# Final residual add of three token tiles moved from a VectorE pass over reloaded rows to an accumulating DMA into the output, with the closing ScalarE/VectorE/GpSimd handshake reworked

A Trainium2 kernel in raw Bass, reviewed for correctness before it was run.

## The reference

~~~python
import jax, jax.numpy as jnp
from jax import lax
import numpy as np
D_MODEL = 2048
BATCH = 1
SEQ = 512
DEPTH = 1
D_MIX = D_MODEL
D_LRU = D_MIX // 2
N_LRU_BLOCKS = 16
LRU_BLOCK = D_LRU // N_LRU_BLOCKS
CONV_WIDTH = 4
LRU_C = 8.0
D_ATT = D_MIX - D_LRU
ATT_HEAD_DIM = 128
N_ATT_HEADS = D_ATT // ATT_HEAD_DIM
Q_BLOCK = 128
D_FF = 4 * D_MODEL
N_MOD = 6
EPS = 1e-6
D_IN_PROJ = 2 * D_LRU + 3 * D_ATT + N_ATT_HEADS
kernel_name = "hymba_rglru_fox_sandwich_adaln"
def rms_norm(x, g):
    xf = x.astype(jnp.float32)
    y = xf * lax.rsqrt(jnp.mean(jnp.square(xf), axis=-1, keepdims=True) + EPS)
    return (y * g.astype(jnp.float32)).astype(x.dtype)
def modulate(h, shift, scale):
    return h * (1 + scale[:, None, :]) + shift[:, None, :]
def causal_depthwise_conv(u, w, b):
    C = u.shape[-1]
    out = lax.conv_general_dilated(
        u, w[:, None, :], window_strides=(1,), padding=[(CONV_WIDTH - 1, 0)],
        dimension_numbers=("NWC", "WIO", "NWC"), feature_group_count=C)
    return out + b
def rg_lru(xc, w_rg, b_rg, w_ig, b_ig, lam):
    B, S, C = xc.shape
    xb = xc.reshape(B, S, N_LRU_BLOCKS, LRU_BLOCK)
    r = jax.nn.sigmoid(jnp.einsum("bsni,nij->bsnj", xb, w_rg).reshape(B, S, C) + b_rg)
    i = jax.nn.sigmoid(jnp.einsum("bsni,nij->bsnj", xb, w_ig).reshape(B, S, C) + b_ig)
    log_a = -LRU_C * r.astype(jnp.float32) * jax.nn.softplus(-lam.astype(jnp.float32))
    a = jnp.exp(log_a)
    mult = jnp.sqrt(-jnp.expm1(2.0 * log_a))
    bx = mult * (i * xc).astype(jnp.float32)
    def combine(left, right):
        a1, b1 = left
        a2, b2 = right
        return a1 * a2, a2 * b1 + b2
    _, h = lax.associative_scan(combine, (a, bx), axis=1)
    return h.astype(xc.dtype)
def fox_attention(q, k, v, log_f):
    B, S, H, Dh = q.shape
    n_blocks = S // Q_BLOCK
    F = jnp.cumsum(log_f, axis=1).transpose(0, 2, 1)
    qb = q.reshape(B, n_blocks, Q_BLOCK, H, Dh).transpose(1, 0, 2, 3, 4)
    Fq = F.reshape(B, H, n_blocks, Q_BLOCK).transpose(2, 0, 1, 3)
    key_pos = jnp.arange(S)
    scale = Dh ** -0.5
    def attend_block(args):
        qi, Fi, blk = args
        s = jnp.einsum("bqhd,bkhd->bhqk", qi, k, preferred_element_type=jnp.float32) * scale
        bias = Fi[..., :, None] - F[..., None, :]
        q_pos = blk * Q_BLOCK + jnp.arange(Q_BLOCK)
        causal = key_pos[None, :] <= q_pos[:, None]
        logits = jnp.where(causal, s + bias, -jnp.inf)
        p = jax.nn.softmax(logits, axis=-1)
        return jnp.einsum("bhqk,bkhd->bqhd", p.astype(v.dtype), v)
    out = lax.map(attend_block, (qb, Fq, jnp.arange(n_blocks)))
    return out.transpose(1, 0, 2, 3, 4).reshape(B, S, H, Dh)
def setup_inputs(seed: int = 0) -> dict:
    key = jax.random.key(seed)
    ks = jax.random.split(key, 24)
    L, D = DEPTH, D_MODEL
    nrm = jax.random.normal
    def gain(k, n):
        return 1.0 + 0.05 * nrm(k, (L, n), jnp.float32)
    a0 = jax.random.uniform(ks[12], (L, D_LRU), jnp.float32, minval=0.9, maxval=0.999)
    return {
        "x": nrm(ks[0], (BATCH, SEQ, D), jnp.float32),
        "c": nrm(ks[1], (BATCH, D), jnp.float32),
        "w_ada": 0.5 * nrm(ks[2], (L, D, N_MOD * D), jnp.float32) * D ** -0.5,
        "b_ada": 0.01 * nrm(ks[3], (L, N_MOD * D), jnp.float32),
        "g_pre_mix": gain(ks[4], D),
        "g_post_mix": gain(ks[5], D),
        "g_pre_mlp": gain(ks[6], D),
        "g_post_mlp": gain(ks[7], D),
        "w_in": nrm(ks[8], (L, D, D_IN_PROJ), jnp.float32) * D ** -0.5,
        "conv_w": nrm(ks[9], (L, CONV_WIDTH, D_LRU), jnp.float32) * CONV_WIDTH ** -0.5,
        "conv_b": 0.01 * nrm(ks[10], (L, D_LRU), jnp.float32),
        "w_rg": nrm(ks[11], (L, N_LRU_BLOCKS, LRU_BLOCK, LRU_BLOCK), jnp.float32) * LRU_BLOCK ** -0.5,
        "b_rg": 0.01 * nrm(ks[13], (L, D_LRU), jnp.float32),
        "w_ig": nrm(ks[14], (L, N_LRU_BLOCKS, LRU_BLOCK, LRU_BLOCK), jnp.float32) * LRU_BLOCK ** -0.5,
        "b_ig": 0.01 * nrm(ks[15], (L, D_LRU), jnp.float32),
        "lru_lambda": jnp.log(a0) - jnp.log1p(-a0),
        "b_forget": jax.random.uniform(ks[16], (L, N_ATT_HEADS), jnp.float32, minval=1.0, maxval=4.0),
        "g_lru_out": gain(ks[17], D_LRU),
        "g_att_out": gain(ks[18], D_ATT),
        "w_out": nrm(ks[19], (L, D_MIX, D), jnp.float32) * D_MIX ** -0.5,
        "w_ff1": nrm(ks[20], (L, D, D_FF), jnp.float32) * D ** -0.5,
        "w_ff2": nrm(ks[21], (L, D_FF, D), jnp.float32) * D_FF ** -0.5,
    }
def reference(x, c, w_ada, b_ada, g_pre_mix, g_post_mix, g_pre_mlp, g_post_mlp, w_in, conv_w, conv_b,
              w_rg, b_rg, w_ig, b_ig, lru_lambda, b_forget, g_lru_out, g_att_out, w_out, w_ff1, w_ff2):
    B, S, _ = x.shape
    c_act = jax.nn.silu(c)
    split_at = [D_LRU, 2 * D_LRU, 2 * D_LRU + D_ATT, 2 * D_LRU + 2 * D_ATT, 2 * D_LRU + 3 * D_ATT]
    for l in range(DEPTH):
        mod = c_act @ w_ada[l] + b_ada[l]
        sh1, sc1, gt1, sh2, sc2, gt2 = jnp.split(mod, N_MOD, axis=-1)
        h = modulate(rms_norm(x, g_pre_mix[l]), sh1, sc1)
        proj = h @ w_in[l]
        u_lru, u_gate, q, k, v, f_logit = jnp.split(proj, split_at, axis=-1)
        xc = causal_depthwise_conv(u_lru, conv_w[l], conv_b[l])
        y_lru = rg_lru(xc, w_rg[l], b_rg[l], w_ig[l], b_ig[l], lru_lambda[l]) * jax.nn.gelu(u_gate)
        q = q.reshape(B, S, N_ATT_HEADS, ATT_HEAD_DIM)
        k = k.reshape(B, S, N_ATT_HEADS, ATT_HEAD_DIM)
        v = v.reshape(B, S, N_ATT_HEADS, ATT_HEAD_DIM)
        log_f = jax.nn.log_sigmoid((f_logit + b_forget[l]).astype(jnp.float32))
        y_att = fox_attention(q, k, v, log_f).reshape(B, S, D_ATT)
        y = jnp.concatenate([rms_norm(y_lru, g_lru_out[l]), rms_norm(y_att, g_att_out[l])], axis=-1) @ w_out[l]
        x = x + gt1[:, None, :] * rms_norm(y, g_post_mix[l])
        h = modulate(rms_norm(x, g_pre_mlp[l]), sh2, sc2)
        y = jnp.square(jax.nn.relu(h @ w_ff1[l])) @ w_ff2[l]
        x = x + gt2[:, None, :] * rms_norm(y, g_post_mlp[l])
    return x
_drawn_inputs = setup_inputs
def setup_inputs(seed=0):
    import zlib
    import numpy as np
    out = dict(_drawn_inputs(seed))
    spreads = {}
    factors = {'b_ada': 3.546,
     'g_pre_mix': 3.179,
     'g_post_mix': 3.594,
     'g_pre_mlp': 3.634,
     'g_post_mlp': 3.89,
     'conv_b': 8.0,
     'b_rg': 57.955,
     'b_ig': 48.554,
     'g_lru_out': 5.506,
     'g_att_out': 5.555}
    for name, (base, spread) in spreads.items():
        noise = np.random.default_rng([zlib.crc32(name.encode()), seed]).standard_normal(out[name].shape)
        drawn = base * np.exp(spread * noise) if base else spread * noise
        out[name] = __import__('jax').numpy.asarray(drawn.astype(out[name].dtype))
    for name, factor in factors.items():
        out[name] = (out[name] * factor).astype(out[name].dtype)
    return out
~~~

## The kernel before

This version passed the check below.

Parts that the change does not touch are left out, as marked.

~~~python
from contextlib import ExitStack
import concourse.bass as bass
from concourse import mybir
F32 = mybir.dt.float32
F32R = mybir.dt.float32r
ALU = mybir.AluOpType
ACT = mybir.ActivationFunctionType
AX = mybir.AxisListType.X
P = 128
EPS = 1e-6
LRU_C = 8.0
MASKED = -1e30
RING = 4
COLS = 512
LAG = 3
def hybrid_layer(nc, x, c, w_ada, b_ada, g_pre_mix, g_post_mix, g_pre_mlp, g_post_mlp, w_in, conv_w, conv_b,
                 w_rg, b_rg, w_ig, b_ig, lru_lambda, b_forget, g_lru_out, g_att_out, w_out, w_ff1, w_ff2, out):
    S, D = x.shape[1], x.shape[2]
    D_LRU, D_ATT, D_FF = conv_b.shape[1], g_att_out.shape[1], w_ff1.shape[2]
    HEADS = b_forget.shape[1]
    DH = D_ATT // HEADS
    CW = conv_w.shape[1]
    LB = w_rg.shape[2]
    KT = D // P
    NT = S // P
    CT = D_LRU // P
    CHUNKS = 16
    FF = D_FF // CHUNKS
    FT = FF // P
# ... lines 30 to 33 left out
    PASSES = [(4, 0, 2), (5, 2, 4), (None, 4, 8)]
    FIRST_UNITS, P_UNIT, Q_UNIT, BACK_UNIT = [], {}, {}, {}
# ... lines 36 to 45 left out
    DONE_PAIRS = {gi: j1 for gi, _, j1 in PASSES if gi is not None}
    V_FROM = [DONE_PAIRS.get(gi, 0) for gi in range(8)]
    START = [8 * gi - sum(V_FROM[:gi]) for gi in range(9)]
    U_LAST = len(FIRST_UNITS)
    U_PROJ = U_LAST + 2
    U_ATT = U_PROJ + START[8]
    U_OUT = U_ATT + HEADS
    U_MLP = U_OUT + 24
    REST = [(2, 0), (0, 1), (1, 1), (2, 1), (3, 0), (3, 1)]
    def ada_after(n):
        u = n - U_OUT
        return (U_PROJ <= n) + (U_PROJ + 22 <= n < U_PROJ + 45) + (3 <= u < 23 and u % 4 != 2)
    stream, main_pos, ada_pos, ada_of = [], {}, {}, {}
    for n in range(U_MLP):
# ... lines 60 to 62 left out
        for _ in range(ada_after(n)):
            a = len(ada_pos)
            ada_of[n].append(a)
            ada_pos[a] = len(stream)
            stream.append(("ada", a))
    POS_MLP = len(stream)
    assert len(ada_pos) == 16 * 8
    HALVES = KT
    PRODUCTS = 14
    W_BEFORE = [1, 1, 1, 1, 1, 1, 1, 1, 1, 1, 2, 2, 2, 0]
    W_MADE = {1: 2, 3: 3, 5: 4, 7: 5, 9: 6, 10: 7, 11: 8, 13: 9}
    assert sum(W_BEFORE) == HALVES
    A11, S_1, S_2, S_4, S_3, A12, A22 = range(7)
    SUM_OF = {1: 1, 2: 2, 4: 3, 6: 4}
    READS_BEFORE = [0, 1, 2, 3, 4, 6, 7]
    LAST = CHUNKS - 1
    LAST_ORDER = (0, 3, 1, 2)
    LAST_COLS = (0, 2, 1, 3)
    SUMS_AT = {14: 0, 20: 1, 26: 2, 28: 3, 33: 4, 36: 5, 40: 6, 45: 7, 52: 8, 57: 9}
    SUMS_IN = {0: 0, 1: 4, 2: 0, 3: 1, 4: 4, 5: 5, 6: 0, 7: 1, 8: 5, 9: 7}
    ADA_COL = [base * D + g * COLS for base in (4, 2, 3, 5) for g in range(4)]
    COLUMNS = {cg: i for i, cg in enumerate((0, 1, 2, 3, 8, 9, 10, 11))}
    ROWS = {cg: i for i, cg in enumerate((4, 5, 6, 7, 12, 13, 14, 15))}
    def width(n):
        return 3 * P if n < U_LAST and FIRST_UNITS[n][0] is None else COLS
    def place(pos):
        return pos % RING, 16 * (pos // RING + 1)
    def unit(n):
        return (*place(main_pos[n]), n % RING)
    def lo_count(n):
        return n + 1
    with ExitStack() as ctx:
        def sb(name, shape, dt=F32):
            return ctx.enter_context(nc.sbuf_tensor(name, shape, dt))
        def sem(name):
            return ctx.enter_context(nc.semaphore(name))
        def overlay(*specs):
            with ExitStack() as phase:
                return [phase.enter_context(nc.sbuf_tensor(n, s, d)) for n, s, d in specs]
# ... lines 102 to 121 left out
        G_PRE_MIX, G_PRE_MLP, CONVW, CONVB, B_RG, B_IG, LAMBDA, G_LRU, G_ATT = 0, 16, 32, 64, 72, 80, 88, 96, 104
# ... lines 123 to 150 left out
        def h_sum_of(kt):
            return x_tok[:, kt // 4, kt % 4 * COLS:(kt % 4 + 1) * COLS]
        def tile_cols(rows, t, part):
            return rows[:, t, :].rearrange("p (s r c) -> p s r c", s=2, r=2)[:, :, part, :]
        def rest(t, r):
# ... lines 156 to 159 left out
        with ExitStack() as whole:
            banks = [whole.enter_context(nc.psum_tensor(f"bank{b}", [P, COLS], F32)) for b in range(8)]
        pairs = [ctx.enter_context(nc.psum_tensor(f"pair{b}", [P, 2, COLS], F32)) for b in range(4)]
        SET_P, SET_Q = banks[:4], banks[4:]
        f_scr = nc.dram_tensor("f_scratch", [HEADS, S], F32, kind="Internal").ap()
        k_scr = nc.dram_tensor("k_scratch", [2 * 4, P, S], F32, kind="Internal").ap()
        x1_scr = nc.dram_tensor("x1_scratch", [S, D], F32, kind="Internal").ap()
        gate_scr = nc.dram_tensor("gate_scratch", [2, D], F32, kind="Internal").ap()
# ... lines 168 to 204 left out
        half_copied, y_sum, y_sq, y_gated = (sem(n) for n in ("half_copied", "y_sum", "y_sq", "y_gated"))
        mix_std, mix_sum, fin_sum = sem("mix_std"), sem("mix_sum"), sem("fin_sum")
        gw_zero = sem("gw_zero")
        xr_in = [sem(f"xr_in{t}") for t in range(NT)]
        x1_done, x1_ssq, x1_sum, x1_std, x1diag_ready, x1_stored = (
            sem(n) for n in ("x1_done", "x1_ssq", "x1_sum", "x1_std", "x1diag_ready", "x1_stored"))
        x1t_done, x1t_act, x1t_dve, rstd_spread, h2_hi_ready, h2_scaled, h2_lo_ready = (
            sem(n) for n in ("x1t_done", "x1t_act", "x1t_dve", "rstd_spread", "h2_hi_ready", "h2_scaled", "h2_lo_ready"))
        mix_tile, out_tile = sem("mix_tile"), sem("out_tile")
        w1_in = [sem(f"w1_in{i}") for i in range(2)]
        w2_in = [sem(f"w2_in{i}") for i in range(4)]
        w1_hi, w1_lo, w1_used = sem("w1_hi"), sem("w1_lo"), sem("w1_used")
        w1_first_lo = sem("w1_first_lo")
        first_half = sem("first_half")
        w2_sum, w2_hi, w2_lo, product_done, product_read = (
            sem(n) for n in ("w2_sum", "w2_hi", "w2_lo", "product_done", "product_read"))
        relu_done, u_done, u_sum, op_hi_ready, op_lo_ready = (
            sem(n) for n in ("relu_done", "u_done", "u_sum", "op_hi_ready", "op_lo_ready"))
        y2_zero, unit_done, y2_done = sem("y2_zero"), sem("unit_done"), sem("y2_done")
        gate_stored, g1_in, g2_in = sem("gate_stored"), sem("g1_in"), sem("g2_in")
        x1r_in = sem("x1r_in")
        f_ssq, y2_gated, fin_std, out_ready, stored = (sem(n) for n in ("f_ssq", "y2_gated", "fin_std", "out_ready", "stored"))
        XS, XR, RL, RA, YS, YR, X1S, X1R_, FS, FR, NM, ES, X1H = 0, 4, 8, 12, 16, 32, 40, 44, 48, 64, 72, 80, 84
        TURNED = [(0, 0), (0, 1), (0, 2), (0, 3), (1, 0), (1, 1), (1, 2), (2, 0), (2, 1), (2, 2), (2, 3), (3, 0),
                  (3, 1), (3, 2), (1, 3), (3, 3)]
        BY_ACT = [(0, 0), (0, 1), (0, 2), (0, 3), (2, 0), (2, 1), (2, 2), (3, 1), (3, 2), (1, 3), (3, 3)]
        BY_DVE = [(1, 0), (3, 0), (2, 3), (1, 1), (1, 2)]
        def turn_bank(t, g):
            if t % 2 == 0:
                return SET_P[g]
            return {(1, 3): SET_Q[1], (3, 3): SET_Q[0]}.get((t, g), SET_Q[g])
        def turned_wait(engine, t, g):
            if (t, g) in BY_ACT:
                engine.wait_ge(x1t_act, BY_ACT.index((t, g)) + 1)
            else:
                engine.wait_ge(x1t_dve, BY_DVE.index((t, g)) + 1)
        def turned_x1(t, g):
            return (x1T[:, 4 * g:4 * g + 4, t * P:(t + 1) * P], turn_bank(t, g)[:, :].rearrange("p (k n) -> p k n", n=P))
        def col(base, i=0, n=1):
            return vcol[:, base + i:base + i + n]
        w_ff23 = w_ff22.rearrange("(c f) n -> c f n", f=FF)
# ... lines 246 to 249 left out
        SCORE_AT = {3: (banks[4], 0), 2: (banks[5], 0), 0: (banks[5], 3 * P), 1: (banks[6], 0)}
        LP_AT = [0, P, 3 * P, 6 * P]
        PT_PSUM = {0: (banks[4], 0), 1: (banks[5], 0), 3: (banks[5], 3 * P), 2: (banks[6], 0)}
        PT_AT = {0: 0, 1: 4 * P, 3: 7 * P, 2: 8 * P}
        @block.sync
        def _(sp):
# ... lines 256 to 304 left out
            def load(pos):
# ... lines 306 to 316 left out
                dst = raw[:, slot, 0:cells].rearrange("p (k n) -> p k n", k=src.shape[1])
                sp.dma_start(dst, src).then_inc(raw_in[slot], 16)
            def start_quarter(j, q):
                i = 4 * j + q
# ... lines 321 to 324 left out
                for part, base in enumerate((D, 0)):
                    src = w_ada2[:, base + j * 256:base + (j + 1) * 256].rearrange("(p k) n -> p k n", p=P)
                    sp.dma_start(gst[q][:, :, part, :], src[:, 4 * q:4 * q + 4]).then_inc(gst_in[q], 16)
            for t in range(NT):
                sp.dma_start(x_tok[:, t], x2[t * P:(t + 1) * P, :]).then_inc(x_in[t], 16)
# ... lines 330 to 379 left out
                if w1_next:
                    w1_free(9)
                    load_w1((ck, 2), 1)
                sp.wait_ge(w2_sum, of((ck, 0), 8, 8))
                load_w2((ck, 1), 0, 3)
                if w1_next:
                    for j in (2, 3):
                        w1_free(8 + j)
                        load_w1((ck, 2), j)
                    sp.wait_ge(w2_sum, of((ck, 1), 8, 1))
                    load_w2((ck, 1), 1, 0)
            iteration(0)
            with sp.Fori(1, CHUNKS - 2) as ck:
                iteration(ck)
            iteration(CHUNKS - 2, w1_next=False)
            for e, which in enumerate(LAST_ORDER):
                sp.wait_ge(w2_lo, LAST * PRODUCTS + e + 1)
                load_w2((LAST, 0), 1, which)
            for t in range(NT):
                for part in range(2):
                    sp.wait_ge(out_ready, 2 * t + part + 1)
                    dst = out2[t * P:(t + 1) * P, :].rearrange("p (s r c) -> p s r c", s=2, r=2)[:, :, part, :]
                    sp.dma_start(dst, tile_cols(x1r, t, part)).then_inc(stored, 16)
            sp.wait_ge(stored, 16 * 2 * NT)
        @block.tensor
        def _(pe):
            def unit_ready(n):
                pe.wait_ge(lo_ready, lo_count(n))
            def w_tile(slot, k, width=COLS):
                return (w_hi[:, slot, k * width:(k + 1) * width], w_lo[:, slot, k * width:(k + 1) * width])
            def feature_major(bank_of, w, act_hi, act_lo, kt, n_kt, blocks=range(4), first=0):
                hi, lo = w
                for m in blocks:
                    b, cols = bank_of[m], slice(m * P, (m + 1) * P)
                    pe.matmul(b[:, :], lo[:, cols], act_hi[:, kt, :], start=(kt == first), stop=False)
                    pe.matmul(b[:, :], hi[:, cols], act_lo[:, kt, :], start=False, stop=False)
                    last = pe.matmul(b[:, :], hi[:, cols], act_hi[:, kt, :], start=False, stop=(kt == n_kt - 1))
                return last
            def token_major(bank_of, w, act_hi, act_lo, kt, n_kt, tiles=range(NT)):
                hi, lo = w
                for t in tiles:
                    b, tok = bank_of[t], slice(t * P, (t + 1) * P)
# ... lines 422 to 514 left out
            GATES_AFTER = {U_PROJ: [0], U_PROJ + 1: [1], U_PROJ + 2: [2], U_PROJ + 3: [3], U_PROJ + 5: [4, 5], U_PROJ + 7: [6, 7]}
# ... lines 516 to 604 left out
            SUMS_READ = {1: (mod_read, 8 + 7), 2: (mod_read, 8 + 8), 3: (gate_ready, 5), 4: (gate_ready, 6), 5: (gate_ready, 7)}
# ... lines 606 to 778 left out
        def _(act):
# ... lines 780 to 784 left out
            def hi_part(n):
# ... lines 786 to 789 left out
                cells = slice(0, 2 * width(n))
                act.activation(w_hi[:, s, cells], raw[:, slot, cells], ACT.Copy).then_inc(hi_ready, 1)
            act.dma_start(cc[:, 0, :], c.rearrange("b (p k) -> (b p) k", p=P)).then_inc(c_in, 16)
            act.wait_ge(c_in, 16)
            act.activation(cc[:, 1, :], cc[:, 0, :], ACT.Exp, scale=-1.0).then_inc(c_exp, 1)
            def row_rms(t):
                act.wait_ge(x_in[t], 16)
# ... lines 797 to 800 left out
                act.activation(stat[:, XR + t:XR + t + 1], stat[:, XS + t:XS + t + 1], ACT.Sqrt, bias=eps[:, :],
                               scale=1.0 / D).then_inc(x_std, 1)
            def copy_turned(t):
                for g in range(4):
                    act.wait_ge(xt_done, 4 * t + g + 1)
                    act.activation(xnT[:, 4 * g:4 * g + 4, t * P:(t + 1) * P],
                                   banks[4 * (t % 2) + g][:, :].rearrange("p (k n) -> p k n", n=P), ACT.Copy).then_inc(xt_copied, 1)
            act.wait_ge(const_ready, 3)
            for t in range(NT):
# ... lines 810 to 812 left out
            act.wait_ge(vec_turned, 1)
            act.activation(vcol[:, :], banks[7][:, 0:112], ACT.Copy).then_inc(vcol_ready, 1)
            act.wait_ge(vcol_ready, 1)
            step(act.activation(lam[:, 0, :], col(LAMBDA, 0, CT), ACT.Abs))
            act.activation(lam[:, 1, :], lam[:, 0, :], ACT.Exp, scale=-1.0).then_inc(lam_exp, 1)
            act.wait_ge(gw_zero, 2)
            for w, dst in ((w_rg, wrg), (w_ig, wig)):
# ... lines 820 to 823 left out
            def spill(which):
# ... lines 825 to 828 left out
                for m in range(4):
                    act.activation(xnT[:, 4 * which + m, :], banks[m][:, :], ACT.Copy).then_inc(spilled, 1)
                act.wait_ge(spilled, 4 * (which + 1))
                act.dma_start(k_scr[kept].rearrange("m p n -> p m n"), xnT[:, kept, :]).then_inc(spill_stored, 16)
            for j in range(8):
# ... lines 834 to 841 left out
                for kt in (2 * j, 2 * j + 1):
                    act.activation(h_hi[:, kt, :], xnT[:, kt, :], ACT.Identity, bias=S1[:, kt:kt + 1],
                                   scale=A1[:, kt:kt + 1]).then_inc(h_hi_ready, 1)
            def copy_u(ch):
                act.activation(ut[:, ch, :], banks[ch][:, :], ACT.Copy).then_inc(u_copied, 1)
            def sigmoids(ch):
                act.wait_ge(z_done, ch + 1)
# ... lines 849 to 873 left out
            for n in range(U_LAST, U_ATT + LAG):
                hi_part(n)
                if n == U_ATT:
                    act.wait_ge(unit_used, U_ATT - 4)
                    for ch in range(CT):
                        act.activation(yl_hi[:, ch, :], hs[:, ch, :], ACT.Copy, scale=col(G_LRU, ch)).then_inc(yl_hi_ready, 1)
                    exps(0)
                done = n - LAG + 1
# ... lines 882 to 902 left out
                if e == 30:
                    act.wait_ge(wf_in, 16)
                    act.wait_ge(wf_zero, 2)
                    act.activation(wf_hi[:, :, 0:HEADS], wf_raw[:, :, :], ACT.Copy).then_inc(wf_hi_ready, 1)
                for gi in (2, 3):
                    if done == U_PROJ + START[gi + 1]:
# ... lines 909 to 912 left out
                        for m in range(4):
                            act.activation(qT[:, 4 * (gi % 2) + m, :], banks[4 * (gi % 2) + m][:, :], ACT.Copy,
                                           scale=DH ** -0.5).then_inc(q_copied, 1)
                if e == START[6] + 3:
                    act.wait_ge(f_done, 1)
# ... lines 918 to 921 left out
                    step(act.activation(ut[0:HEADS, 1, :], ut[0:HEADS, 0, :], ACT.Abs))
                    act.activation(ut[0:HEADS, 2, :], ut[0:HEADS, 1, :], ACT.Exp, scale=-1.0).then_inc(f_exp, 1)
                if e == START[7] + 1:
                    act.wait_ge(row_done, 1)
                    act.activation(stat[:, RL:RL + NT], banks[2][:, 0:NT], ACT.Sqrt, bias=eps[:, :], scale=1.0 / D_LRU).then_inc(row_std, 1)
                for gi in (6, 7):
                    if done == U_PROJ + START[gi + 1]:
                        act.wait_ge(unit_used, done)
                        act.wait_ge(nf_stored, 16)
                        for t in range(NT):
                            act.activation(vv[:, t, (gi - 6) * COLS:(gi - 5) * COLS], banks[(4, 0)[gi - 6] + t][:, :],
                                           ACT.Copy).then_inc(v_copied, 1)
            def copy_pt(h):
                if h:
                    act.wait_ge(pv_done, h)
                for e, (b, c0, width, dst) in enumerate(((banks[6], 0, 2 * P, PT_AT[2]), (banks[5], 0, 4 * P, PT_AT[1]),
                                                         (banks[4], 0, 4 * P, PT_AT[0]))):
                    act.wait_ge(pt_done, 3 * h + e + 1)
                    act.activation(PT[:, dst:dst + width], b[:, c0:c0 + width], ACT.Copy).then_inc(pt_copied, 1)
            def head_out(h):
                act.wait_ge(pv_done, h + 1)
# ... lines 943 to 946 left out
                act.activation(g_row[:, :], banks[7][:, :], ACT.Square).then_inc(ya_sq, 1)
                act.activation(ya_hi[:, h, :], banks[7][:, :], ACT.Copy, scale=col(G_ATT, h)).then_inc(ya_hi_ready, 1)
            def copy_half(bank_of, dst):
                for t in range(NT):
                    act.activation(dst(t), bank_of[t][:, :], ACT.Copy, scale=stat[:, RL + t:RL + t + 1]).then_inc(half_copied, 1)
            act.wait_ge(row_ready, 1)
            for h in range(HEADS):
# ... lines 954 to 980 left out
            for n in range(U_OUT + LAG, U_MLP):
                hi_part(n)
                done = n - LAG + 1 - U_OUT
                if done == 3:
                    act.wait_ge(row_done, 2)
                    act.activation(stat[:, RA:RA + NT], banks[4][:, 0:NT], ACT.Sqrt, bias=eps[:, :], scale=1.0 / D_ATT).then_inc(row_std, 1)
                if done and done % 4 == 0:
                    mix_evacuation(done // 4 - 1)
            def mix_root(t):
                act.wait_ge(mix_sum, t + 1)
                act.activation(stat[:, YR + t:YR + t + 1], stat[:, YR + t:YR + t + 1], ACT.Sqrt, bias=eps[:, :],
                               scale=1.0 / D).then_inc(mix_std, 1)
            def square_x1(t, half):
                act.wait_ge(x1_done, 4 * t + 2 * half + 2)
# ... lines 995 to 997 left out
            def x1_root(t):
                act.wait_ge(x1_sum, t + 1)
                act.activation(stat[:, X1S + t:X1S + t + 1], stat[:, X1S + t:X1S + t + 1], ACT.Sqrt, bias=eps[:, :],
                               scale=1.0 / D).then_inc(x1_std, 1)
            def copy_turned_x1(t, g):
                act.wait_ge(x1t_done, TURNED.index((t, g)) + 1)
                dst, src = turned_x1(t, g)
                act.activation(dst, src, ACT.Copy).then_inc(x1t_act, 1)
            def modulate(kt):
                act.wait_ge(h2_scaled, kt + 1)
                act.activation(h_hi[:, kt, :], x1T[:, kt, :], ACT.Identity, bias=S2[:, kt:kt + 1]).then_inc(h2_hi_ready, 1)
            def w1_high(ck, j, first=False):
# ... lines 1010 to 1012 left out
                else:
                    act.wait_ge(w1_used, of(ck, 8, j - 1))
                act.activation(w_hi[:, 2 + j % 2], w1_raw[:, j % 2], ACT.Copy).then_inc(w1_hi, 1)
            for t in range(NT):
                if t == NT - 1:
# ... lines 1018 to 1032 left out
            def w2_high(ck, n, first=False):
# ... lines 1034 to 1043 left out
                else:
                    act.wait_ge(product_done, of(ck, PRODUCTS, n - 1))
                act.activation(w_hi[:, n % 2], src, ACT.Copy).then_inc(w2_hi, 1)
            def rectify(ck, g, first=False):
                if first and g == 0:
# ... lines 1049 to 1058 left out
            def operand_high(ck, i, first=False):
# ... lines 1060 to 1065 left out
                src = s_tmp[:, :, :] if i in (S_1, S_2, S_4) else u_block(i)
                act.activation(op_hi[:, i], src, ACT.Copy).then_inc(op_hi_ready, 1)
            def next_operands(ck):
                rectify(ck, 0)
# ... lines 1070 to 1094 left out
            def last_high(e):
# ... lines 1096 to 1101 left out
                else:
                    act.wait_ge(unit_done, e - 3)
                act.activation(w_hi[:, (2, 3, 0, 1)[e % 4]], raw[:, which], ACT.Copy).then_inc(w2_hi, 1)
            for kt in range(KT):
                modulate(kt)
# ... lines 1107 to 1120 left out
            iteration(CHUNKS - 2, last=True)
            def last_operand_high(i, src):
                act.wait_ge(product_done, LAST * PRODUCTS + (8 + i - PRODUCTS))
                act.activation(op_hi[:, i], src, ACT.Copy).then_inc(op_hi_ready, 1)
            last_high(0)
            rectify((LAST, 0), 0)
# ... lines 1127 to 1135 left out
            last_operand_high(A22, u_block(A22))
            for e in range(2, 4):
                last_high(e)
            def final_square(g, t):
                act.wait_ge(y2_done, 2 * g + t // 2 + 1)
                if g or t:
                    act.wait_ge(f_ssq, 4 * g + t)
                cols = slice(LAST_COLS[g] * COLS, (LAST_COLS[g] + 1) * COLS)
                act.activation(junk3[:, 0, :], y2[:, t, cols], ACT.Square,
                               accum_out=stat[:, FS + 4 * t + g:FS + 4 * t + g + 1]).then_inc(f_ssq, 1)
            last_high(4)
            last_high(5)
            for t in range(NT):
                final_square(0, t)
            last_high(6)
            last_high(7)
            for t in range(NT):
                final_square(1, t)
            for t in range(NT):
                for r in range(2):
                    act.wait_ge(y2_done, 4 + 2 * t + r + 1)
                    act.wait_ge(f_ssq, 8 + 2 * t + r)
                    act.activation(junk3[:, 0, :], rest(t, r), ACT.Square,
                                   accum_out=stat[:, FS + 4 * t + 2 + r:FS + 4 * t + 3 + r]).then_inc(f_ssq, 1)
                act.wait_ge(fin_sum, t + 1)
                act.activation(stat[:, FR + t:FR + t + 1], stat[:, FR + t:FR + t + 1], ACT.Sqrt, bias=eps[:, :],
                               scale=1.0 / D).then_inc(fin_std, 1)
        @block.vector
        def _(dve):
            steps = [0]
            def step(ins):
                ins.then_inc(dve_step, 1)
                steps[0] += 1
                dve.wait_ge(dve_step, steps[0])
            def lo_part(n):
                slot, _, s = unit(n)
                dve.wait_ge(hi_ready, n + 1)
                cells = slice(0, 2 * width(n))
                dve.tensor_tensor(w_lo[:, s, cells], raw[:, slot, cells], w_hi[:, s, cells].bitcast(F32), ALU.subtract).then_inc(lo_ready, 1)
            def log1p_part(e, d, s, s2, q):
                step(dve.tensor_scalar(d, e, 2.0, None, ALU.add))
                step(dve.reciprocal(d, d))
                step(dve.tensor_tensor(s, e, d, ALU.mult))
                step(dve.tensor_tensor(s2, s, s, ALU.mult))
# ... lines 1180 to 1327 left out
            def softmax_rows(h):
                dve.wait_ge(nf_in[h % 2], 16 * (h // 2 + 1))
                dve.wait_ge(nfm_ready, h + 1)
                for e, i in enumerate((1, 0, 2, 3)):
# ... lines 1332 to 1336 left out
                    L = LP[:, LP_AT[i]:LP_AT[i] + (i + 1) * P]
# ... lines 1338 to 1345 left out
                for i in range(NT):
                    L = LP[:, LP_AT[i]:LP_AT[i] + (i + 1) * P]
                    dve.tensor_scalar(L, L, stat[:, ES + i:ES + i + 1], None, ALU.mult).then_inc(prob_ready, 1)
            for n in range(U_LAST, U_ATT + LAG):
# ... lines 1350 to 1381 left out
                if e == START[7] + 2:
                    dve.wait_ge(row_std, 1)
                    dve.reciprocal(stat[:, RL:RL + NT], stat[:, RL:RL + NT]).then_inc(row_ready, 1)
            def head_low(h):
                dve.wait_ge(ya_hi_ready, h + 1)
# ... lines 1387 to 1396 left out
            def sum_y(r, t):
                g = REST[r][0]
                cols = slice(g * COLS, (g + 1) * COLS)
                dve.scalar_tensor_tensor(yg[:, t, cols], (SET_P, SET_Q)[r % 2][t][:, :], stat[:, RA + t:RA + t + 1],
                                         yacc[:, t, g, :] if g < 2 else yg[:, t, cols], ALU.mult, ALU.add).then_inc(y_sum, 1)
            def gate_y(r, t):
                g = REST[r][0]
                cols = slice(g * COLS, (g + 1) * COLS)
                dve.wait_ge(y_sq, 4 * [1, 2, 3, 5].index(r) + t + 1)
                dve.wait_ge(g1_in, 16)
                dve.tensor_tensor(yg[:, t, cols], yg[:, t, cols], G1[:, cols], ALU.mult).then_inc(y_gated, 1)
            for n in range(U_OUT + LAG, U_MLP):
                lo_part(n)
# ... lines 1410 to 1433 left out
            def gate_last(t):
                cols = slice(REST[last][0] * COLS, (REST[last][0] + 1) * COLS)
                dve.wait_ge(y_sum, 12 + t + 1)
                dve.tensor_tensor(yq[:, t % 2, :], yg[:, t, cols], G1[:, cols], ALU.mult).then_inc(y_gated, 1)
            def sum_x1(t):
                dve.wait_ge(x1_ssq, 2 * t + 2)
# ... lines 1440 to 1445 left out
            def copy_turned_x1(t, g):
                dve.wait_ge(x1t_done, TURNED.index((t, g)) + 1)
                dst, src = turned_x1(t, g)
                dve.tensor_copy(dst, src).then_inc(x1t_dve, 1)
            dve.wait_ge(g1_in, 16)
            for t in range(NT):
# ... lines 1452 to 1463 left out
                for g in range(4):
                    cols = slice(g * COLS, (g + 1) * COLS)
                    dve.scalar_tensor_tensor(yg[:, t, cols], yq[:, t % 2, :] if g == REST[last][0] else yg[:, t, cols],
                                             stat[:, YR + t:YR + t + 1], src[:, cols], ALU.mult, ALU.add).then_inc(x1_done, 1)
                if t:
                    x1_diagonal(t - 1)
# ... lines 1470 to 1494 left out
            def w2_low(ck, n):
# ... lines 1496 to 1498 left out
                s = n % 2
                dve.tensor_tensor(w_lo[:, s], src, w_hi[:, s].bitcast(F32), ALU.subtract).then_inc(w2_lo, 1)
            def w2_total(ck, n, first=False):
                r, i = divmod(n, 7)
# ... lines 1503 to 1517 left out
            def operand_low(ck, i):
                dve.wait_ge(op_hi_ready, of(ck, 7, i + 1))
                src = s_tmp[:, :, :] if i in (S_1, S_2, S_4) else u_block(i)
                dve.tensor_tensor(op_lo[:, i], src, op_hi[:, i].bitcast(F32), ALU.subtract).then_inc(op_lo_ready, 1)
            def operand_total(ck, i):
                s = s_tmp[:, :, :]
# ... lines 1524 to 1536 left out
            TARGETS = ([C11], [C22], [C12], [C12], [C21, C22], [C11], [C21])
# ... lines 1538 to 1550 left out
            def last_low(e):
                dve.wait_ge(w2_hi, LAST * PRODUCTS + e + 1)
                s = (2, 3, 0, 1)[e % 4]
                dve.tensor_tensor(w_lo[:, s], raw[:, LAST_ORDER[e % 4]], w_hi[:, s].bitcast(F32), ALU.subtract).then_inc(w2_lo, 1)
            def last_operand_low(e, i, src):
                dve.wait_ge(op_hi_ready, LAST * 7 + e + 1)
                dve.tensor_tensor(op_lo[:, i], src, op_hi[:, i].bitcast(F32), ALU.subtract).then_inc(op_lo_ready, 1)
            def iteration(ck, first=False, last=False):
                for n in range(PRODUCTS):
# ... lines 1560 to 1583 left out
            def gate_out(g, t):
                dve.wait_ge(f_ssq, 4 * g + t + 1)
                cols = slice(LAST_COLS[g] * COLS, (LAST_COLS[g] + 1) * COLS)
                dve.tensor_tensor(y2[:, t, cols], y2[:, t, cols], G2[:, cols], ALU.mult).then_inc(y2_gated, 1)
            scale_turned(0)
            copy_turned_x1(*BY_DVE[2])
# ... lines 1590 to 1616 left out
            def add_out(g):
                dve.wait_ge(unit_done, 2 * g + 2)
                cols = slice(LAST_COLS[g] * COLS, (LAST_COLS[g] + 1) * COLS)
                for th in range(2):
                    y = y2[:, 2 * th:2 * th + 2, cols]
                    dve.tensor_tensor(y, y, pairs[g % 2 * 2 + th][:, :, :], ALU.add).then_inc(y2_done, 1)
            last_operand_low(2, A12, u_block(A12))
# ... lines 1624 to 1626 left out
            dve.wait_ge(product_read, LAST * 16)
            add_out(0)
            last_low(6)
            last_low(7)
            dve.wait_ge(g2_in, 16)
            for t in range(NT):
                gate_out(0, t)
            add_out(1)
            for t in range(NT):
                gate_out(1, t)
            def close_rest(t, r):
                dve.wait_ge(out_tile, 2 * t + r + 1)
                dve.tensor_tensor(rest(t, r), rest(t, r), pairs[t][:, r, :], ALU.add).then_inc(y2_done, 1)
                dve.wait_ge(y2_done, 4 + 2 * t + r + 1)
                cols = slice(LAST_COLS[2 + r] * COLS, (LAST_COLS[2 + r] + 1) * COLS)
                dve.tensor_tensor(gated[:, t % 2, r, :], rest(t, r), G2[:, cols], ALU.mult).then_inc(y2_gated, 1)
            def scale_known(t):
                dve.wait_ge(fin_std, t + 1)
                step(dve.reciprocal(stat[:, FR + t:FR + t + 1], stat[:, FR + t:FR + t + 1]))
                dve.wait_ge(x1r_in, 16 * NT)
            def finish(t, part):
                dve.wait_ge(y2_gated, (t + 5, 8 + 2 * t + 2)[part])
                out_cols = tile_cols(x1r, t, part)
                src = (tile_cols(y2, t, 0), gated[:, t % 2])[part]
                dve.scalar_tensor_tensor(out_cols, src, stat[:, FR + t:FR + t + 1], out_cols,
                                         ALU.mult, ALU.add).then_inc(out_ready, 1)
            for t in range(NT):
                close_rest(t, 0)
                if t:
                    scale_known(t - 1)
                    finish(t - 1, 0)
                    finish(t - 1, 1)
                close_rest(t, 1)
                dve.wait_ge(f_ssq, 8 + 2 * t + 2)
                dve.tensor_reduce(stat[:, FR + t:FR + t + 1], stat[:, FS + 4 * t:FS + 4 * t + 4], AX, ALU.add).then_inc(fin_sum, 1)
            scale_known(NT - 1)
            finish(NT - 1, 0)
            finish(NT - 1, 1)
        @block.gpsimd
        def _(pool):
            pool.memset(ident[:, :], 0.0).then_inc(pool_step, 1)
            pool.memset(causal[:, :], 0.0).then_inc(pool_step, 1)
            pool.wait_ge(pool_step, 2)
            pool.affine_select(out=ident[:, :], in_=ident[:, :], compare_op=ALU.not_equal, fill=1.0, base=0,
                               pattern=[[-1, P]], channel_multiplier=1).then_inc(const_ready, 1)
            pool.memset(ones[:, :], 1.0).then_inc(const_ready, 1)
            pool.memset(eps[:, :], EPS).then_inc(const_ready, 1)
            pool.memset(acc_init[:, :], 0.0).then_inc(const_ready, 1)
            pool.affine_select(out=causal[:, :], in_=causal[:, :], compare_op=ALU.is_ge, fill=MASKED, base=0,
                               pattern=[[-1, P]], channel_multiplier=1).then_inc(pool_step, 1)
            for row, v, tall in ((G_PRE_MIX, g_pre_mix, KT), (G_PRE_MLP, g_pre_mlp, KT), (CONVB, conv_b, CT), (B_RG, b_rg, CT),
                                 (B_IG, b_ig, CT), (LAMBDA, lru_lambda, CT), (G_LRU, g_lru_out, CT), (G_ATT, g_att_out, CT)):
                pool.dma_start(vrow[row:row + tall, :], v.rearrange("l (r n) -> (l r) n", n=P)).then_inc(vec_in, 16)
            pool.dma_start(vrow[CONVW:CONVW + CW * CT, :], conv_w.rearrange("l w (r n) -> (l w r) n", n=P)).then_inc(vec_in, 16)
            pool.dma_start(bf[:, :], b_forget.rearrange("l h -> h l")).then_inc(bf_in, 16)
            pool.dma_start(wf_raw[:, :, :], w_in2[:, 2 * D_LRU + 3 * D_ATT:].rearrange("(k p) n -> p k n", p=P)).then_inc(wf_in, 16)
# ... lines 1683 to 1752 left out
                dst = xr2[:, :] if t == 2 else xr[:, t % 2, :]
                pool.dma_start(dst, x2[t * P:(t + 1) * P, :]).then_inc(xr_in[t], 16)
            pool.wait_ge(att_ssq, HEADS)
            load_gain(4)
            pool.wait_ge(pv_done, HEADS)
            pool.dma_start(G1[:, :], gate_scr[0:1, :].to_broadcast([P, D])).then_inc(g1_in, 16)
            load_x(2)
            store_gate(4)
            load_gain(5)
            pool.wait_ge(y_sum, 8)
            load_x(0)
            load_x(1)
            store_gate(5)
            load_gain(6)
            store_gate(6)
            load_gain(7)
            for t in range(NT):
                pool.wait_ge(x1_done, 4 * (t + 1))
                pool.dma_start(x1_scr[t * P:(t + 1) * P, :], yg[:, t, :]).then_inc(x1_stored, 16)
                if t == 1:
                    load_x(3)
            pool.wait_ge(x1_stored, 16 * NT)
            pool.wait_ge(x1t_done, len(TURNED))
            pool.wait_ge(h2_lo_ready, KT)
            pool.memset(y2[:, :, :], 0.0).then_inc(y2_zero, 1)
            store_gate(7)
            pool.wait_ge(gate_stored, 16 * 8)
            pool.wait_ge(w1_used, 8 * CHUNKS)
            pool.dma_start(G2[:, :], gate_scr[1:2, :].to_broadcast([P, D])).then_inc(g2_in, 16)
            for t in range(NT):
                pool.dma_start(x1r[:, t, :], x1_scr[t * P:(t + 1) * P, :]).then_inc(x1r_in, 16)
    return nc
_INS = ['x', 'c', 'w_ada', 'b_ada', 'g_pre_mix', 'g_post_mix', 'g_pre_mlp', 'g_post_mlp', 'w_in', 'conv_w', 'conv_b',
        'w_rg', 'b_rg', 'w_ig', 'b_ig', 'lru_lambda', 'b_forget', 'g_lru_out', 'g_att_out', 'w_out', 'w_ff1', 'w_ff2']
def kernel(**inputs):
    import numpy as _np
    import concourse.bacc as _bacc
    from concourse import mybir as _mybir
    from concourse.bass_utils import run_bass_kernel_spmd as _run
    nc = _bacc.Bacc("TRN2", target_bir_lowering=False, num_devices=1)
    arrays, args = {}, []
    for name in _INS:
        a = _np.ascontiguousarray(inputs[name])
        arrays[f"in_{name}_dram"] = a
        args.append(nc.dram_tensor(f"in_{name}_dram", a.shape, _mybir.dt.from_np(a.dtype), kind="ExternalInput").ap())
    shape = tuple(inputs["x"].shape)
    args.append(nc.dram_tensor("out_0_dram", shape, _mybir.dt.float32, kind="ExternalOutput").ap())
    hybrid_layer(nc, *args)
    r = _run(nc, [arrays], core_ids=[0])
    return r.results[0]["out_0_dram"]
~~~

## The change

For the first `BY_SUM` = 3 token tiles, the residual `x1` is written straight into `out2` when it is made. ScalarE later scales the gated MLP result by the reciprocal root into `x1r`, and a GpSimd DMA with `accum_op=ALU.add` adds it to those output rows. This takes the two `finish` passes per tile and the `x1` reload off the tail for those tiles; only the last tile keeps the old path. `fin_sum` now counts both the row sum and the reciprocal of each tile, and a new semaphore `out_scaled` covers reuse of `gated` and starts the accumulating stores.

~~~diff
--- before.py
+++ after.py
@@ -77,8 +77,9 @@
     READS_BEFORE = [0, 1, 2, 3, 4, 6, 7]
     LAST = CHUNKS - 1
     LAST_ORDER = (0, 3, 1, 2)
     LAST_COLS = (0, 2, 1, 3)
+    BY_SUM = 3
     SUMS_AT = {14: 0, 20: 1, 26: 2, 28: 3, 33: 4, 36: 5, 40: 6, 45: 7, 52: 8, 57: 9}
     SUMS_IN = {0: 0, 1: 4, 2: 0, 3: 1, 4: 4, 5: 5, 6: 0, 7: 1, 8: 5, 9: 7}
     ADA_COL = [base * D + g * COLS for base in (4, 2, 3, 5) for g in range(4)]
     COLUMNS = {cg: i for i, cg in enumerate((0, 1, 2, 3, 8, 9, 10, 11))}
@@ -223,8 +224,9 @@
         y2_zero, unit_done, y2_done = sem("y2_zero"), sem("unit_done"), sem("y2_done")
         gate_stored, g1_in, g2_in = sem("gate_stored"), sem("g1_in"), sem("g2_in")
         x1r_in = sem("x1r_in")
         f_ssq, y2_gated, fin_std, out_ready, stored = (sem(n) for n in ("f_ssq", "y2_gated", "fin_std", "out_ready", "stored"))
+        out_scaled = sem("out_scaled")
         XS, XR, RL, RA, YS, YR, X1S, X1R_, FS, FR, NM, ES, X1H = 0, 4, 8, 12, 16, 32, 40, 44, 48, 64, 72, 80, 84
         TURNED = [(0, 0), (0, 1), (0, 2), (0, 3), (1, 0), (1, 1), (1, 2), (2, 0), (2, 1), (2, 2), (2, 3), (3, 0),
                   (3, 1), (3, 2), (1, 3), (3, 3)]
         BY_ACT = [(0, 0), (0, 1), (0, 2), (0, 3), (2, 0), (2, 1), (2, 2), (3, 1), (3, 2), (1, 3), (3, 3)]
@@ -394,14 +396,14 @@
             iteration(CHUNKS - 2, w1_next=False)
             for e, which in enumerate(LAST_ORDER):
                 sp.wait_ge(w2_lo, LAST * PRODUCTS + e + 1)
                 load_w2((LAST, 0), 1, which)
-            for t in range(NT):
+            for t in range(BY_SUM, NT):
                 for part in range(2):
-                    sp.wait_ge(out_ready, 2 * t + part + 1)
+                    sp.wait_ge(out_ready, 2 * (t - BY_SUM) + part + 1)
                     dst = out2[t * P:(t + 1) * P, :].rearrange("p (s r c) -> p s r c", s=2, r=2)[:, :, part, :]
                     sp.dma_start(dst, tile_cols(x1r, t, part)).then_inc(stored, 16)
-            sp.wait_ge(stored, 16 * 2 * NT)
+            sp.wait_ge(stored, 16 * (BY_SUM + 2 * (NT - BY_SUM)))
         @block.tensor
         def _(pe):
             def unit_ready(n):
                 pe.wait_ge(lo_ready, lo_count(n))
@@ -1150,15 +1152,24 @@
             last_high(6)
             last_high(7)
             for t in range(NT):
                 final_square(1, t)
+            def scale_out(t):
+                act.wait_ge(fin_sum, t + 2 + min(t + 1, NT - 1))
+                act.wait_ge(y2_gated, 8 + 2 * t + 2)
+                for part in range(2):
+                    src = (tile_cols(y2, t, 0), gated[:, t % 2])[part]
+                    act.activation(tile_cols(x1r, t, part), src, ACT.Copy,
+                                   scale=stat[:, FR + t:FR + t + 1]).then_inc(out_scaled, 1)
             for t in range(NT):
                 for r in range(2):
                     act.wait_ge(y2_done, 4 + 2 * t + r + 1)
                     act.wait_ge(f_ssq, 8 + 2 * t + r)
                     act.activation(junk3[:, 0, :], rest(t, r), ACT.Square,
                                    accum_out=stat[:, FS + 4 * t + 2 + r:FS + 4 * t + 3 + r]).then_inc(f_ssq, 1)
-                act.wait_ge(fin_sum, t + 1)
+                    if t and not r:
+                        scale_out(t - 1)
+                act.wait_ge(fin_sum, 2 * t + 1)
                 act.activation(stat[:, FR + t:FR + t + 1], stat[:, FR + t:FR + t + 1], ACT.Sqrt, bias=eps[:, :],
                                scale=1.0 / D).then_inc(fin_std, 1)
         @block.vector
         def _(dve):
@@ -1641,28 +1652,30 @@
                 cols = slice(LAST_COLS[2 + r] * COLS, (LAST_COLS[2 + r] + 1) * COLS)
                 dve.tensor_tensor(gated[:, t % 2, r, :], rest(t, r), G2[:, cols], ALU.mult).then_inc(y2_gated, 1)
             def scale_known(t):
                 dve.wait_ge(fin_std, t + 1)
-                step(dve.reciprocal(stat[:, FR + t:FR + t + 1], stat[:, FR + t:FR + t + 1]))
-                dve.wait_ge(x1r_in, 16 * NT)
+                dve.reciprocal(stat[:, FR + t:FR + t + 1], stat[:, FR + t:FR + t + 1]).then_inc(fin_sum, 1)
             def finish(t, part):
                 dve.wait_ge(y2_gated, (t + 5, 8 + 2 * t + 2)[part])
                 out_cols = tile_cols(x1r, t, part)
                 src = (tile_cols(y2, t, 0), gated[:, t % 2])[part]
                 dve.scalar_tensor_tensor(out_cols, src, stat[:, FR + t:FR + t + 1], out_cols,
                                          ALU.mult, ALU.add).then_inc(out_ready, 1)
             for t in range(NT):
+                if t >= 2:
+                    dve.wait_ge(out_scaled, 2 * (t - 1))
                 close_rest(t, 0)
                 if t:
                     scale_known(t - 1)
-                    finish(t - 1, 0)
-                    finish(t - 1, 1)
                 close_rest(t, 1)
                 dve.wait_ge(f_ssq, 8 + 2 * t + 2)
                 dve.tensor_reduce(stat[:, FR + t:FR + t + 1], stat[:, FS + 4 * t:FS + 4 * t + 4], AX, ALU.add).then_inc(fin_sum, 1)
             scale_known(NT - 1)
-            finish(NT - 1, 0)
-            finish(NT - 1, 1)
+            dve.wait_ge(fin_sum, 2 * NT)
+            dve.wait_ge(x1r_in, 16 * (NT - BY_SUM))
+            for t in range(BY_SUM, NT):
+                finish(t, 0)
+                finish(t, 1)
         @block.gpsimd
         def _(pool):
             pool.memset(ident[:, :], 0.0).then_inc(pool_step, 1)
             pool.memset(causal[:, :], 0.0).then_inc(pool_step, 1)
@@ -1767,9 +1780,9 @@
             store_gate(6)
             load_gain(7)
             for t in range(NT):
                 pool.wait_ge(x1_done, 4 * (t + 1))
-                pool.dma_start(x1_scr[t * P:(t + 1) * P, :], yg[:, t, :]).then_inc(x1_stored, 16)
+                pool.dma_start((out2 if t < BY_SUM else x1_scr)[t * P:(t + 1) * P, :], yg[:, t, :]).then_inc(x1_stored, 16)
                 if t == 1:
                     load_x(3)
             pool.wait_ge(x1_stored, 16 * NT)
             pool.wait_ge(x1t_done, len(TURNED))
@@ -1778,10 +1791,13 @@
             store_gate(7)
             pool.wait_ge(gate_stored, 16 * 8)
             pool.wait_ge(w1_used, 8 * CHUNKS)
             pool.dma_start(G2[:, :], gate_scr[1:2, :].to_broadcast([P, D])).then_inc(g2_in, 16)
-            for t in range(NT):
+            for t in range(BY_SUM, NT):
                 pool.dma_start(x1r[:, t, :], x1_scr[t * P:(t + 1) * P, :]).then_inc(x1r_in, 16)
+            for t in range(BY_SUM):
+                pool.wait_ge(out_scaled, 2 * (t + 1))
+                pool.dma_start(out2[t * P:(t + 1) * P, :], x1r[:, t, :], accum_op=ALU.add).then_inc(stored, 16)
     return nc
 _INS = ['x', 'c', 'w_ada', 'b_ada', 'g_pre_mix', 'g_post_mix', 'g_pre_mlp', 'g_post_mlp', 'w_in', 'conv_w', 'conv_b',
         'w_rg', 'b_rg', 'w_ig', 'b_ig', 'lru_lambda', 'b_forget', 'g_lru_out', 'g_att_out', 'w_out', 'w_ff1', 'w_ff2']
 def kernel(**inputs):
~~~

## The check

The check is the build for the chip, then a run in the instruction-level simulator with its race detector on. The run must end, and the outputs must be finite and agree with the reference within bounds. The ways it can end:

A. it passes
B. a data race: two accesses to the same memory (SBUF, PSUM or DRAM) that nothing orders, a PSUM bank conflict among them
C. a semaphore race: a wait that different increments can meet, or an increment or clear that is not ordered with a wait and can change what the wait sees
D. deadlock or hang: instructions wait on each other for ever, whether the build finds the cycle, the simulator stops, or the run times out
E. NaN or inf turns up in an output or on the way
F. wrong values: finite, but they differ from the reference by more than the check allows
G. a read of memory that was never written or still holds another tile's data, or an access out of bounds
H. the build refuses the kernel: no space, an operand or instruction that the hardware rules do not allow, or a check of the builder such as low-precision accumulation
I. the chip stops the program with an error

## The review, before the run

The riskiest part is the closing loop, where ScalarE and VectorE wait on each other through `fin_sum`, `fin_std`, `f_ssq`, `y2_done` and `out_scaled`. NT is 512 / 128 = 4.

**`fin_sum` increments.** Only VectorE raises it: once per `tensor_reduce` and once per reciprocal in `scale_known`. `scale_known(t - 1)` sits between `close_rest(t, 0)` and `close_rest(t, 1)`. Program order therefore gives:
- reduce(0) = 1
- reciprocal(0) = 2, reduce(1) = 3
- reciprocal(1) = 4, reduce(2) = 5
- reciprocal(2) = 6, reduce(3) = 7
- reciprocal(3) = 8

The left-out lines can hardly add more. The old `act.wait_ge(fin_sum, t + 1)` guarded the root exactly, and that version passed.

**`fin_sum` waits.** The root waits `2 * t + 1` = 1, 3, 5, 7, which are exactly the reduces. VectorE's `2 * NT` = 8 before `finish` is also right. `scale_out(t)` waits `t + 2 + min(t + 1, NT - 1)` = 3, 5, 7 for t = 0, 1, 2. The reciprocals it needs are counts 2, 4, 6, so each wait asks for the reduce of the next tile as well.

**Whether that extra count can arrive.** ScalarE calls `scale_out(t - 1)` under `if t and not r`, after the square of (t, 0) and before the square of (t, 1). For t = 1:
- `f_ssq` holds 8 from the two `final_square` groups, then 9 and 10 from tile 0, then 11 from square (1, 0).
- ScalarE then stops at `fin_sum >= 3`.
- VectorE does reciprocal(0), so `fin_sum` = 2. It runs `close_rest(1, 1)` and stops at `dve.wait_ge(f_ssq, 8 + 2 * t + 2)` = 12.
- The twelfth `f_ssq` increment is the square of (1, 1), which stands behind the blocked wait in ScalarE's stream.

ScalarE needs reduce(1), reduce(1) needs square (1, 1), and square (1, 1) needs ScalarE. Nothing else raises either semaphore, so the cycle closes at t = 1. GpSimd then stays at `out_scaled >= 2`, and SP stays at `out_ready >= 1`. A wait of `2 * t + 2` would be met by the reciprocal alone.

**Other places checked.**
- `y2_gated >= 8 + 2 * t + 2` in `scale_out`: 8 from `gate_out` plus two per closed tile gives 10, 12, 14. These are reachable.
- `gated[:, t % 2]` reuse: `out_scaled >= 2 * (t - 1)` before tiles 2 and 3 covers ScalarE's reads of tiles 0 and 1. The counts are sound.
- `stat` FR column: the reduce, root and reciprocal are ordered through `fin_sum` and `fin_std`. Dropping `step` is covered by the final wait for 8.
- `stored`: three accumulating DMAs and two plain ones give 80, which equals `16 * (BY_SUM + 2 * (NT - BY_SUM))`.
- `x1r_in`: one load, waited as 16.
- DRAM order: the `x1` rows go to `out2` and GpSimd waits `x1_stored, 16 * NT` long before accumulating there. Rows of different tiles are disjoint. SP writes only tile 3.
- Accumulating DMA: it is issued from GpSimd, the one path on which the Trainium skill's page "DMA: Bandwidth & Descriptors" allows accumulate. Both sides are float32.
- `x1r` written by ScalarE in `scale_out`, which holds no wait on `w1_used`: the last `y2_done` counts come after the last products, so first-layer weight use is over by dependency.
- Numerics: scale then add equals the old multiply-add up to rounding.

The least trusted line is `act.wait_ge(fin_sum, t + 2 + min(t + 1, NT - 1))`. Its count fits a schedule in which the reciprocal of tile t follows the reduce of tile t + 1, which is not the order VectorE runs here.

Chances: A 2%, B 1%, C 1%, D 94%, E 0%, F 1%, G 0%, H 1%, I 0%.

Forecast: D.

## The result

The version deadlocked.

~~~text
DeadlockException: Deadlock detected!
simulate(): machine quiescent with 6 timeline(s) still parked — deadlock:
  core 0 I-10351: parked on SemWait { wait: SyncWait { sync_type: semaphore, id: 248, ant_name: Some("f_ssq"), wait_mode: sem_ge_imm, wait_value: Some(12), wait_reg: None }, receive_overhead_ns: 7 }
  core 0 I-10353: parked on DeviceAcquire { device: Engine { engine: DVE, component: WAIT_STAGE }, role: OTHER, parts: DeviceParts { mask: 65535, mode: 0 } }
  core 0 I-10605: parked on SemWait { wait: SyncWait { sync_type: semaphore, id: 253, ant_name: Some("out_scaled"), wait_mode: sem_ge_imm, wait_value: Some(2), wait_reg: None }, receive_overhead_ns: 8 }
  core 0 I-10618: parked on SemWait { wait: SyncWait { sync_type: semaphore, id: 97, ant_name: Some("barrier_Pool_Activation_PE_DVE_SP_release"), wait_mode: sem_ge_imm, wait_value: Some(1), wait_reg: None }, receive_overhead_ns: 12 }
  core 0 I-7603: parked on SemWait { wait: SyncWait { sync_type: semaphore, id: 199, ant_name: Some("fin_sum"), wait_mode: sem_ge_imm, wait_value: Some(3), wait_reg: None }, receive_overhead_ns: 4 }
  core 0 I-925: parked on SemWait { wait: SyncWait { sync_type: semaphore, id: 251, ant_name: Some("out_ready"), wait_mode: sem_ge_imm, wait_value: Some(1), wait_reg: None }, receive_overhead_ns: 0 }
  Core 0: ACT waits for DVE, DVE waits for ACT.
  The program has branches, so an instruction said to be still to come may never run.
  Core 0: ACT is stuck at I-7603 (EventSemaphore, just before kernel.py:1161): fin_sum (Sem199) is 2 and must be >= 3. DVE I-10351 (TensorReduce, kernel.py:1671) would add 1, but DVE is stuck at it; 5 more instructions would add to it.
  Core 0: DVE is stuck at I-10351 (TensorReduce, kernel.py:1671): f_ssq (Sem248) is 11 and must be >= 12. ACT I-7608 (Activation, kernel.py:1167) would add 1, but comes 4 instructions after I-7603, where ACT is stuck; 4 more instructions would add to it.
  Core 0: PE is stuck at I-10618 (EventSemaphore, just after kernel.py:760): barrier_Pool_Activation_PE_DVE_SP_release (Sem97) is 0 and must be >= 1. PL I-10625 (EventSemaphore) would add 4, but comes 6 instructions after I-10605, where PL is stuck.
  Core 0: PL is stuck at I-10605 (DMACopy, kernel.py:1799): out_scaled (Sem253) is 0 and must be >= 2. ACT I-7604 (Activation, kernel.py:1161) would add 1, but comes 1 instruction after I-7603, where ACT is stuck; 5 more instructions would add to it.
[cut]
~~~

## The repair

A later version passed the same check. Against the failing version:

~~~diff
--- before.py
+++ after.py
@@ -396,19 +396,19 @@
             iteration(CHUNKS - 2, w1_next=False)
             for e, which in enumerate(LAST_ORDER):
                 sp.wait_ge(w2_lo, LAST * PRODUCTS + e + 1)
                 load_w2((LAST, 0), 1, which)
             for t in range(BY_SUM, NT):
                 for part in range(2):
                     sp.wait_ge(out_ready, 2 * (t - BY_SUM) + part + 1)
                     dst = out2[t * P:(t + 1) * P, :].rearrange("p (s r c) -> p s r c", s=2, r=2)[:, :, part, :]
                     sp.dma_start(dst, tile_cols(x1r, t, part)).then_inc(stored, 16)
-            sp.wait_ge(stored, 16 * (BY_SUM + 2 * (NT - BY_SUM)))
+            sp.wait_ge(stored, 16 * 2 * (NT - BY_SUM))
         @block.tensor
         def _(pe):
             def unit_ready(n):
                 pe.wait_ge(lo_ready, lo_count(n))
             def w_tile(slot, k, width=COLS):
                 return (w_hi[:, slot, k * width:(k + 1) * width], w_lo[:, slot, k * width:(k + 1) * width])
             def feature_major(bank_of, w, act_hi, act_lo, kt, n_kt, blocks=range(4), first=0):
                 hi, lo = w
                 for m in blocks:
@@ -1148,19 +1148,19 @@
             last_high(4)
             last_high(5)
             for t in range(NT):
                 final_square(0, t)
             last_high(6)
             last_high(7)
             for t in range(NT):
                 final_square(1, t)
             def scale_out(t):
-                act.wait_ge(fin_sum, t + 2 + min(t + 1, NT - 1))
+                act.wait_ge(fin_sum, 2 * t + 2)
                 act.wait_ge(y2_gated, 8 + 2 * t + 2)
                 for part in range(2):
                     src = (tile_cols(y2, t, 0), gated[:, t % 2])[part]
                     act.activation(tile_cols(x1r, t, part), src, ACT.Copy,
                                    scale=stat[:, FR + t:FR + t + 1]).then_inc(out_scaled, 1)
             for t in range(NT):
                 for r in range(2):
                     act.wait_ge(y2_done, 4 + 2 * t + r + 1)
                     act.wait_ge(f_ssq, 8 + 2 * t + r)
@@ -1790,19 +1790,20 @@
             pool.memset(y2[:, :, :], 0.0).then_inc(y2_zero, 1)
             store_gate(7)
             pool.wait_ge(gate_stored, 16 * 8)
             pool.wait_ge(w1_used, 8 * CHUNKS)
             pool.dma_start(G2[:, :], gate_scr[1:2, :].to_broadcast([P, D])).then_inc(g2_in, 16)
             for t in range(BY_SUM, NT):
                 pool.dma_start(x1r[:, t, :], x1_scr[t * P:(t + 1) * P, :]).then_inc(x1r_in, 16)
             for t in range(BY_SUM):
                 pool.wait_ge(out_scaled, 2 * (t + 1))
-                pool.dma_start(out2[t * P:(t + 1) * P, :], x1r[:, t, :], accum_op=ALU.add).then_inc(stored, 16)
+                pool.dma_start(out2[t * P:(t + 1) * P, :], x1r[:, t, :], accum_op=ALU.add).then_inc(x1_stored, 16)
+            pool.wait_ge(x1_stored, 16 * (NT + BY_SUM))
     return nc
 _INS = ['x', 'c', 'w_ada', 'b_ada', 'g_pre_mix', 'g_post_mix', 'g_pre_mlp', 'g_post_mlp', 'w_in', 'conv_w', 'conv_b',
         'w_rg', 'b_rg', 'w_ig', 'b_ig', 'lru_lambda', 'b_forget', 'g_lru_out', 'g_att_out', 'w_out', 'w_ff1', 'w_ff2']
 def kernel(**inputs):
     import numpy as _np
     import concourse.bacc as _bacc
     from concourse import mybir as _mybir
     from concourse.bass_utils import run_bass_kernel_spmd as _run
     nc = _bacc.Bacc("TRN2", target_bir_lowering=False, num_devices=1)
~~~

## Which parts matter

Each of these was run through the same check:

- only the part of the repair at lines 405 to 405 (from `sp.wait_ge(stored, 16 * (BY_SUM + 2 * (NT - BY_SUM)))`) of the failing version: deadlocked, as before
- only the part of the repair at lines 1157 to 1157 (from `act.wait_ge(fin_sum, t + 2 + min(t + 1, NT - 1))`) of the failing version: failed with a semaphore race ("SemaphoreRace: SP (I-925) increments semaphore 252:stored from 48 to 64 and is not ordered after Pool (I-10623)'s wait for it >= 48, which can be met by Pool (I-10605) (incremented it to 16), Pool (I-10607) (incremented it to 32), Pool (I-10609) (incremented it to 48) and also by Pool (I-10607) (incremented it to 32), Pool (I-10609) (incremented it to 48) and this update: on hardware the wait may pass after either.")
- only the part of the repair at lines 1799 to 1799 (from `pool.dma_start(out2[t * P:(t + 1) * P, :], x1r[:, t, :], accum_op=ALU.`) of the failing version: deadlocked, as before
- the repair without its part at lines 405 to 405 (from `sp.wait_ge(stored, 16 * (BY_SUM + 2 * (NT - BY_SUM)))`) of the failing version: deadlocked, as before
- the repair without its part at lines 1157 to 1157 (from `act.wait_ge(fin_sum, t + 2 + min(t + 1, NT - 1))`) of the failing version: deadlocked, as before
- the repair without its part at lines 1799 to 1799 (from `pool.dma_start(out2[t * P:(t + 1) * P, :], x1r[:, t, :], accum_op=ALU.`) of the failing version: failed with a semaphore race ("SemaphoreRace: SP (I-925) increments semaphore 252:stored from 48 to 64 and is not ordered after Pool (I-10623)'s wait for it >= 48, which can be met by Pool (I-10605) (incremented it to 16), Pool (I-10607) (incremented it to 32), Pool (I-10609) (incremented it to 48) and also by Pool (I-10607) (incremented it to 32), Pool (I-10609) (incremented it to 48) and this update: on hardware the wait may pass after either.")

## Why

**The fault.** The cause is `act.wait_ge(fin_sum, t + 2 + min(t + 1, NT - 1))` in `scale_out`. It asks for one increment more than `scale_out` needs. VectorE cannot make that increment until ScalarE has got past the wait.

**Code order, trip t = 1.**
- ScalarE: the square of (1, 0), then `scale_out(0)`, then the square of (1, 1).
- VectorE: `close_rest(1, 0)`, then `scale_known(0)`, `close_rest(1, 1)`, the wait for `f_ssq`, and the `tensor_reduce` of tile 1.

**The counts.** `fin_sum` is 1 after the reduce of tile 0 and 2 after its reciprocal. The reduce of tile 1 would make it 3. `f_ssq` is 8 after the two `final_square` groups, 10 after tile 0, and 11 after the square of (1, 0).

ScalarE now runs `scale_out(0)`, whose wait is 0 + 2 + min(1, 3) = 3. VectorE has raised `fin_sum` to 2 and stands at `dve.wait_ge(f_ssq, 8 + 2 * t + 2)`, which is 12. The twelfth `f_ssq` increment is the square of (1, 1), behind ScalarE's wait. The third `fin_sum` increment is the reduce, behind VectorE's wait.

The tool prints the same numbers: `fin_sum (Sem199) is 2 and must be >= 3` and `f_ssq (Sem248) is 11 and must be >= 12`. GpSimd at `out_scaled` and SP at `out_ready` wait downstream of this pair.

**What removes the deadlock.** The new wait is `act.wait_ge(fin_sum, 2 * t + 2)`, that is 2, 4 and 6. Those are exactly the reciprocals of tiles 0, 1 and 2, which VectorE issues before it needs the next square. This is a cure: the scale value is still waited for, and the needless demand is gone. The repair without this line deadlocked.

**A second fault lay behind it.** With only line 1157 repaired, the check failed with a semaphore race on `stored`. The failing version raises `stored` from two engines: three accumulating DMAs from GpSimd and two plain stores from SP. A wait of GpSimd's for 48 could be met by GpSimd's three increments, or by two of them and one of SP's.

Lines 1799 and 405 remove this together. The accumulating DMAs now raise `x1_stored`, which in the printed code only GpSimd raises and waits for. The added wait is 16 * (4 + 3) = 112, after the earlier wait for 64. `stored` belongs to SP alone, and its wait falls to 16 * 2 = 32.

Each is needed. Without the change at 1799 the race stays. Without the change at 405 the run deadlocked. By count, SP would then wait for 80 while only 32 can come; that run's message is not printed.

**What is not settled.** No printed line of the GpSimd block waits for `stored` at 48. The instruction numbers place that wait after the three accumulating DMAs and before GpSimd's release of the closing barrier (I-10625), so it seems to be added when the block is closed. The part at 1799 holds two changes, the new semaphore and the added wait for 112. Either one without the other was not run.

## On a chip

The deadlock would hang a chip as well, because the wait values cannot be met in any timing; the Trainium skill's page "Debugging Trainium Hangs" gives an unsatisfiable set of semaphore waits as a cause of kernel hangs. For the race on `stored`, the tool says that "on hardware the wait may pass after either"; nothing shown settles whether wrong output would follow, since SP's wait for 80 still needs all five stores.

## The review in hindsight

The review forecast D and named the cause. The deciding step was to list the `fin_sum` increments in VectorE's program order and set them against the waits: "each wait asks for the reduce of the next tile as well". It then placed the square of (1, 1) behind the blocked wait in ScalarE's stream. Its numbers, 2 against 3 and 11 against 12, are the tool's, and its replacement wait is the one in the repair.

There is one real flaw. The review passed `stored` with "three accumulating DMAs and two plain ones give 80, which equals `16 * (BY_SUM + 2 * (NT - BY_SUM))`". That checks the total only. It did not remark that the change makes two engines raise a semaphore which, in the printed code, only SP's stores had raised before. This became the next failure once the deadlock was gone. The wait for 48 that the race concerns stands in no printed line. The sharing was visible in the two `.then_inc(stored, 16)` lines.

## What to carry to other kernels

When a semaphore comes to count two kinds of event whose increments arrive in one engine's program order (DMA completions need not arrive in issue order), write the increments down in that order and check each wait against the number of the event it needs. Then ask whether a larger wait value depends on work that stands behind the wait in the waiter's own stream. When stores move to another engine, do not stop at a matching total: a semaphore raised by DMAs of two engines can meet a wait in more than one way. Giving each engine's stores their own count, with that engine's wait, passed here.
